# A change to a kernel

A Trainium2 kernel in raw Bass. Each change is traced through the code before it is run; then its result is given, and at the end why.

## The inputs

From the reference program:

~~~python
D_MODEL = 1024
BATCH = 1
SEQ = 512
DEPTH = 1
CHUNK = 64
MEM_LEN = 256
MIX_DIM = D_MODEL
GLA_HEADS = 4
GLA_DV = MIX_DIM // 2 // GLA_HEADS
GLA_DK = GLA_DV // 2
GLA_GATE_RANK = 16
GLA_TAU = 16.0
SB_HEADS = 8
SB_HD = MIX_DIM // 2 // SB_HEADS
SB_BLOCK = 128
MEM_HEADS = 4
MEM_HD = D_MODEL // MEM_HEADS
N_EXPERTS = 32
TOP_K = 4
D_EXPERT = D_MODEL
SWIGLU_LIMIT = 7.0
SWIGLU_ALPHA = 1.702
EXPERT_BLOCK = 128
EPS = 1e-5
Q_G = GLA_HEADS * GLA_DK
V_G = GLA_HEADS * GLA_DV
SB_W = SB_HEADS * SB_HD
IN_SPLITS = (Q_G, Q_G, V_G, GLA_GATE_RANK, V_G, SB_W, SB_W, SB_W)
IN_DIM = sum(IN_SPLITS)
IN_OFFSETS = tuple(int(v) for v in np.cumsum(IN_SPLITS)[:-1])
kernel_name = "hybrid_gla_stickbreak_moe_block"
_drawn_inputs = setup_inputs
def setup_inputs(seed: int = 0) -> dict:
    key = jax.random.key(seed)
    ks = jax.random.split(key, 24)
    def nrm(k, shape, scale):
        return jax.random.normal(k, shape, jnp.float32) * scale
    def gain(k, shape):
        return 1.0 + 0.05 * jax.random.normal(k, shape, jnp.float32)
    L = DEPTH
    return {
        'x': nrm(ks[0], (BATCH, SEQ, D_MODEL), 1.0),
        'mem': nrm(ks[1], (BATCH, MEM_LEN, D_MODEL), 1.0),
        'g_mix': gain(ks[2], (L, D_MODEL)),
        'w_in': nrm(ks[3], (L, D_MODEL, IN_DIM), D_MODEL ** -0.5),
        'w_gla_gate': nrm(ks[4], (L, GLA_GATE_RANK, Q_G), GLA_GATE_RANK ** -0.5),
        'b_gla_gate': nrm(ks[5], (L, Q_G), 0.5),
        'g_gla_head': gain(ks[6], (L, GLA_DV)),
        'w_out': nrm(ks[7], (L, MIX_DIM, D_MODEL), MIX_DIM ** -0.5),
        'g_mem_q': gain(ks[8], (L, D_MODEL)),
        'g_mem_kv': gain(ks[9], (L, D_MODEL)),
        'w_mq': nrm(ks[10], (L, D_MODEL, MEM_HEADS * MEM_HD), D_MODEL ** -0.5),
        'w_mk': nrm(ks[11], (L, D_MODEL, MEM_HEADS * MEM_HD), D_MODEL ** -0.5),
        'w_mv': nrm(ks[12], (L, D_MODEL, MEM_HEADS * MEM_HD), D_MODEL ** -0.5),
        'w_mo': nrm(ks[13], (L, MEM_HEADS * MEM_HD, D_MODEL), (MEM_HEADS * MEM_HD) ** -0.5),
        'g_ffn': gain(ks[14], (L, D_MODEL)),
        'w_router': nrm(ks[15], (L, D_MODEL, N_EXPERTS), D_MODEL ** -0.5),
        'b_router': nrm(ks[16], (L, N_EXPERTS), 0.01),
        'w_gu': nrm(ks[17], (L, N_EXPERTS, D_MODEL, 2 * D_EXPERT), D_MODEL ** -0.5),
        'b_gu': nrm(ks[18], (L, N_EXPERTS, 2 * D_EXPERT), 0.02),
        'w_down': nrm(ks[19], (L, N_EXPERTS, D_EXPERT, D_MODEL), D_EXPERT ** -0.5),
        'b_down': nrm(ks[20], (L, N_EXPERTS, D_MODEL), 0.02),
        'g_final': gain(ks[21], (D_MODEL,)),
    }
def setup_inputs(seed=0):
    import zlib
    import numpy as np
    out = dict(_drawn_inputs(seed))
    spreads = {}
    factors = {'b_gu': 5.846, 'b_down': 6.682}
    for name, (base, spread) in spreads.items():
        noise = np.random.default_rng([zlib.crc32(name.encode()), seed]).standard_normal(out[name].shape)
        drawn = base * np.exp(spread * noise) if base else spread * noise
        out[name] = __import__('jax').numpy.asarray(drawn.astype(out[name].dtype))
    for name, factor in factors.items():
        out[name] = (out[name] * factor).astype(out[name].dtype)
    return out
~~~

## The kernel

This version passes the check below. Parts that the changes do not touch are left out, as marked.

~~~python
from contextlib import ExitStack
import numpy as np
import concourse.bass as bass
from concourse import mybir
F32 = mybir.dt.float32
F32R = mybir.dt.float32r
I32 = mybir.dt.int32
U32 = mybir.dt.uint32
ALU = mybir.AluOpType
ACT = mybir.ActivationFunctionType
AX = mybir.AxisListType
P = 128
T = 512
TT = T // P
D = 1024
KT = D // P
M = 256
MT_ = M // P
# ... lines 19 to 24 left out
E = 32
K = 4
C = 80
CS = 64
CX = 32
CP = CS + CX
STATIC = 2
BIG = 16
BASE_PAIRS = (E - STATIC) // 2
OVER_BLOCKS = (T - CS) // CS
MORE = 32
# ... lines 36 to 42 stand in the diff
class Banks:
    def __init__(self):
        self.names, self.bank, self.taker, self.before = [], {}, {}, {}
        self.last, self.next = {}, 0
    def add(self, name, taker, pool=tuple(range(8))):
        b = pool[self.next % len(pool)]
        self.next += 1
        self.before[name] = self.last.get(b)
        self.last[b] = name
        self.names.append(name)
        self.bank[name], self.taker[name] = b, taker
# ... lines 54 to 101 left out
        for half in range(2):
# ... lines 103 to 129 left out
SB_SEG = [(0, 0, 0), (1, 0, 512), (2, 0, 896), (2, 256, 1152)]
SB_COLS = 1280
def build(nc, x, mem, g_mix, w_in, w_gla_gate, b_gla_gate, g_gla_head, w_out, g_mem_q, g_mem_kv,
          w_mq, w_mk, w_mv, w_mo, g_ffn, w_router, b_router, w_gu, b_gu, w_down, b_down, g_final,
# ... lines 134 to 140 stand in the diff
        def sem(name):
            return ctx.enter_context(nc.semaphore(name))
        ring = sb("ring", [P, 6, 4096])
        scratch = ring[:, 4:6, :].rearrange("p a b -> p (a b)")
        x_at = nc.sbuf_base
        ring_at = x_at - 4 * 6 * 4096
        X = sb("X", [P, TT, D])
        a_at = nc.sbuf_base
        A = sb("A", [P, 4096])
        h_at = nc.sbuf_base
        H = sb("H", [P, KT, T])
# ... lines 152 to 155 left out
        vg_at = nc.sbuf_base
        VGb = sb("VGb", [P, 2048])
        RGb = sb("RGb", [P, 2048])
        STb = sb("STb", [P, 2048])
# ... lines 160 to 166 stand in the diff
        neg_tri = sb("neg_tri", [P, P])
        neg_ones = sb("neg_ones", [P, P])
        chunk_after = sb("chunk_after", [P, P])
        before = sb("before", [P, P])
# ... lines 171 to 202 left out
        vm = STb[:, :].rearrange("p (i d) -> p i d", i=MT_)
# ... lines 204 to 211 left out
        pick_rank = QGb[:, 544:560]
# ... lines 213 to 220 left out
        pad_row = QGb[:, 972:973]
        neg_slot = QGb[:, 973:974]
        b_rt = QGb[:, 976:1008]
# ... lines 224 to 230 stand in the diff
        gates_T = STb[P - E:P, 1536:2048]
        bias_rows = H[P - E:P, 6:8, :].rearrange("p a b -> p (a b)")
        no_rows = H[0:P - E, 6:8, :].rearrange("p a b -> p (a b)")
        no_gates = STb[0:P - E, 1536:2048]
        sums = [QGb[:, 320 + 48 * b:368 + 48 * b] for b in range(2)]
# ... lines 236 to 250 left out
        pick_slot = QGb[:, 744:760]
        pick_has = QGb[:, 760:776]
# ... lines 253 to 275 stand in the diff
        gl_rows = [A[:, 0:1536], VGb[:, 0:1536]]
        gate_t = [A[:, 1536:2304], RGb[:, 0:768]]
# ... lines 278 to 285 stand in the diff
        scratch_r = ring_r[:, 4:6, :].rearrange("p a b -> p (a b)")
        sb_hi = [scratch_r[:, 2560 * b:2560 * b + SB_COLS] for b in range(2)]
        sb_lo = [scratch_r[:, 2560 * b + SB_COLS:2560 * b + 2 * SB_COLS] for b in range(2)]
        neg_tri_r = nc.alloc_sbuf_tensor_at("neg_tri_r", [P, P], F32R, offset=tri_at)
# ... lines 290 to 298 left out
        km_lo = nc.alloc_sbuf_tensor_at("km_lo", [P, KT, M], F32R, offset=v_at)
        vm_hi = nc.alloc_sbuf_tensor_at("vm_hi", [P, MT_, D], F32R, offset=vg_at)
        vm_lo = nc.alloc_sbuf_tensor_at("vm_lo", [P, MT_, D], F32R, offset=vg_at + 16384)
# ... lines 302 to 308 stand in the diff
        psum = ctx.enter_context(nc.psum_tensor("psum", [P, 8, 512], F32))
        def bank(name):
            return psum[:, plan.bank[name], :]
        s_const = sem("constants_built")
        s_x = [sem(f"x_tile_loaded_{i}") for i in range(TT)]
# ... lines 314 to 330 left out
        s_gfin = sem("g_final_loaded")
# ... lines 332 to 366 left out
        s_pthi = sem("turned_probs_hi_ready")
# ... lines 368 to 375 stand in the diff
        s_picks = sem("picks_ready")
        s_gatee = sem("gates_by_expert_ready")
        s_upto = sem("pick_counts_summed")
        s_onehot = sem("tile_pick_onehots_ready")
# ... lines 380 to 401 left out
        s_yhi = sem("item_y_hi_ready")
# ... lines 403 to 412 stand in the diff
        s_xfin = sem("last_item_rows_added")
# ... lines 414 to 416 left out
        class Chain:
            def __init__(self, engine, semaphore):
                self.engine, self.sem, self.n = engine, semaphore, 0
            def inc(self, ins):
                self.n += 1
                ins.then_inc(self.sem, 1)
            def wait(self):
                self.engine.wait_ge(self.sem, self.n)
            def link(self, ins):
                self.inc(ins)
                self.wait()
        def wait_filled(eng, name):
            eng.wait_ge(s_full, plan.filled(name))
# ... lines 430 to 498 left out
        def _(sp):
            for part in range(4):
                ks = slice(2 * part, 2 * part + 2)
                sp.dma_start(xT[:, ks, :], x_t[:, ks, :]).then_inc(s_xT[part], 16)
                sp.dma_start(slot(0)[:, ks, :], w_q[:, ks, :]).then_inc(s_q[part] if part < 3 else s_w[0], 16)
            for n, (s, src, after) in enumerate(LOADS):
                if n == X_AGAIN:
                    for i in range(TT):
                        wait_filled(sp, ("rg", 3))
                        sp.dma_start(X[:, i, :], x[0, i * P:(i + 1) * P, :]).then_inc(s_x[i], 16)
                if after is not None:
                    wait_filled(sp, after)
                if n == 0:
                    continue
                if n == 1:
                    for u in range(2):
                        ks = slice(4 * u, 4 * u + 4)
                        sp.dma_start(slot(s)[:, ks, :], src[:, ks, :]).then_inc(s_w[s] if u else s_khalf, 16)
                    for i in range(TT):
                        sp.dma_start(x_first[:, i, :], x[0, i * P:(i + 1) * P, :]).then_inc(s_x[i], 16)
                    continue
                if n == 2:
                    sp.dma_start(w_glr[:, :, :], cols(w_in, GLR, 16)).then_inc(s_small, 16)
                    sp.dma_start(w_gate[0:16, :], w_gla_gate[0, :, :]).then_inc(s_small, 16)
                    sp.dma_start(w_gate[16:32, :], w_gla_gate[0, :, :]).then_inc(s_small, 16)
                    sp.dma_start(w_gate[32:33, :], b_gla_gate[0:1, :]).then_inc(s_small, 16)
                sp.dma_start(slot(s), src).then_inc(s_w[s], 16)
                if n == 2:
                    sp.dma_start(bguT[:, :, :], b_gu_t).then_inc(s_bgu, 16)
            def load_gu(e, c):
# ... lines 529 to 537 stand in the diff
            for i in range(TT):
                sp.wait_ge(s_xn, TT + i + 1)
                sp.dma_start(rows_dram[i * P:(i + 1) * P, :], xn[:, i, :]).then_inc(s_rowsout, 16)
            for c in range(2):
                wait_filled(sp, SLOT_FREED[c // 2])
                load_down(0, c)
            sp.wait_ge(s_xrow, 16)
            wait_filled(sp, SLOT_FREED[1])
# ... lines 546 to 552 stand in the diff
            sp.wait_ge(s_items, 1)
            pairs = sp.value_load(pairs_less_1_i[0:1, 0:1], min_val=BASE_PAIRS - 1, max_val=MAX_PAIRS - 1) + 1
            def item(t):
                return sp.value_load(item_expert[0:1, bass.ds(t, 1)], min_val=0, max_val=E - 1)
            def load_item_gu(t, e):
                for c in range(4):
                    sp.wait_ge(s_gused, 4 * t - 4 + c + 1)
                    load_gu(e, c)
            def load_item_down(t, e):
                for c in range(4):
                    sp.wait_ge(s_dused, 4 * t - 4 + c + 1)
                    load_down(e, c)
            with sp.Fori(1, pairs + 1) as i:
                load_item_gu(2 * i, item(2 * i))
                load_item_down(2 * i - 1, item(2 * i - 1))
                load_item_gu(2 * i + 1, item(2 * i + 1))
# ... lines 569 to 580 stand in the diff
            sp.wait_ge(s_out, 16 * len(FINAL))
        @block.tensor
        def _(pe):
            mm = nc.tensor.matmul
# ... lines 585 to 665 left out
            def fill(g):
# ... lines 667 to 736 left out
            def sb_seg(h, i, skip=0):
                bk, col, _ = SB_SEG[i]
                n = T - (i + skip) * P
                return psum[:, 3 * (h % 2) + bk, col + skip * P:col + skip * P + n]
            def sb_scores(p):
                for i in range(TT):
                    for u in range(2):
                        r = 64 * u
                        last = mm(sb_seg(u, i), lhsT=ksT[r:r + 64, p, i * P:(i + 1) * P],
                                  rhs=qsT[r:r + 64, p, i * P:T], start=SB_SEG[i][1] == 0, stop=True,
                                  skip_group_check=True)
                last.then_inc(s_sbz, 1)
            def sb_suffix(h):
                pe.wait_ge(s_sblo, h + 1)
                for part in (sb_hi[h % 2], sb_lo[h % 2]):
                    for i in range(TT):
                        for i2 in range(i, TT):
                            o = SB_SEG[i2][2]
                            last = mm(sb_seg(h, i, i2 - i), lhsT=(neg_tri_r if i2 == i else neg_ones_r)[:, :],
                                      rhs=part[:, o:o + T - i2 * P], start=False, stop=True,
                                      skip_group_check=True)
                last.then_inc(s_sbsuf, 1)
            def sb_out(p):
                b = begin(("av", p))
                pe.wait_ge(s_sbam, 2 * p + 2)
                for i in range(TT):
                    o = SB_SEG[i][2]
                    for u in range(2):
                        r, c = 64 * u, (2 * p + u) * 64
                        last = mm(b[r:r + 64, i * P:T], lhsT=vs[:, i, c:c + 64],
                                  rhs=sb_w[u][:, o:o + T - i * P], start=i == 0, stop=i == TT - 1,
                                  skip_group_check=True)
# ... lines 769 to 789 left out
            def out_part(i, f, first, last):
                for j, (a, b) in enumerate(((0, 0), (0, 1), (1, 0))):
                    ins = mm(bank(("y1", i, 0)), lhsT=(MIX_lo if a else H_hi)[:, f, i * P:(i + 1) * P],
                             rhs=chunk_part("out0", b)[:, f, :], start=first and j == 0, stop=last and j == 2,
                             skip_group_check=True)
# ... lines 795 to 930 left out
            def route_table(i):
                b = begin(("table",)) if i == 0 else bank(("table",))
                if i == TT - 1:
# ... lines 934 to 940 stand in the diff
            def route_gates():
                b = begin(("tgate",))
                for i in range(TT):
                    if i % 2 == 0:
# ... lines 945 to 951 stand in the diff
                i = step[1]
# ... lines 953 to 984 left out
            SET = ((3, 4, 5), (0, 1, 2))
            Y = 5
            SPREAD = ((6, 7), (3, 4), (6, 7), (6, 7))
            LAST_BANKS = ((0, 1), (3, 4), (6, 7), (5, 2))
            LAST_Y = 2
            def x_transpose(t, b, big):
                n = C if big else CS
                per = 4 if big else KT
                for k in range(KT):
                    last = nc.tensor.transpose(psum[:, SET[b][k // per], (k % per) * n:(k % per + 1) * n],
                                               x_rows[0:n, k * P:(k + 1) * P], ident[0:n, 0:n])
# ... lines 996 to 1018 stand in the diff
                for k2 in range(2):
# ... lines 1020 to 1038 left out
            def gate_lin(t, b, big, more=True, spreads=False, bias=False, extras=None):
# ... lines 1040 to 1043 left out
                for c in range(4):
# ... lines 1045 to 1047 left out
                    def before_last():
                        if not spreads:
                            return
                        if c == 0 and big:
                            pe.wait_ge(s_yrow, extras)
                        if c == 2:
# ... lines 1054 to 1058 left out
                            pe.wait_ge(s_radd, 2 * t - 5)
                        if c == 3:
                            pe.wait_ge(s_radd, 2 * t - 3)
# ... lines 1062 to 1113 left out
            def down(t, b, big, extra_to=SET[1][2], spreads=False):
                def tile_free():
                    if spreads:
                        pe.wait_ge(s_radd, 2 * t)
# ... lines 1118 to 1140 left out
            gate_lin(1, 1, True)
# ... lines 1142 to 1148 stand in the diff
            wait_emptied(pe, ("gatesT",))
            down(0, 0, True, extra_to=SPREAD[0][0])
# ... lines 1151 to 1153 left out
            pairs = pe.value_load(pairs_less_1_i[0:1, 0:1], min_val=BASE_PAIRS - 1, max_val=MAX_PAIRS - 1) + 1
# ... lines 1155 to 1178 left out
            def tile_free():
                pe.wait_ge(s_radd, 2 * t)
# ... lines 1181 to 1188 left out
            def tiles_free():
                pe.wait_ge(s_radd, 2 * t + 1)
# ... lines 1191 to 1203 left out
        def _(act):
# ... lines 1205 to 1208 left out
            def took(name, ins):
                assert plan.taker[name] == "act"
                ch_took[0] += 1
                assert plan.emptied(name) == ch_took[0], name
                ins.then_inc(s_act_took, 1)
# ... lines 1214 to 1267 left out
            def fill(g):
# ... lines 1269 to 1413 left out
            for hp in range(2):
                for i in range(TT):
                    act.wait_ge(s_smax, TT * hp + i + 1)
                    b = bank(("sc", i, hp))
                    for u in range(2):
                        h = 2 * hp + u
                        c = 4 * i + h
                        ins = go(probs[:, i, h, :], b[:, u * 256:(u + 1) * 256], ACT.Exp,
                                 bias=neg_max[:, c:c + 1], accum_out=row_sum[:, c:c + 1])
# ... lines 1423 to 1526 left out
        def _(dve):
# ... lines 1528 to 1530 left out
            def took(name, ins):
                assert plan.taker[name] == "dve"
                n_took[0] += 1
                assert plan.emptied(name) == n_took[0], name
                ins.then_inc(s_dve_took, 1)
# ... lines 1536 to 1619 left out
            def fill(g):
# ... lines 1621 to 1846 left out
            def over_picks(a, n):
                return a.unsqueeze(2).broadcast_to([P, K, n])
            def choose(i):
# ... lines 1850 to 1863 left out
                v.tensor_single_scalar(neg_v0[:, i:i + 1], top_v[:, i, 0:1], -1.0, ALU.mult).then_inc(s_negv, 1)
# ... lines 1865 to 1880 left out
            def sum_gates(i):
                tile = slice(K * i, K * i + K)
                ch.wait()
                v.reduce_sum(gate_e[:, i, :], pick_rhs[:, tile, 2 * E:3 * E].rearrange("p k e -> p e k"), AX.X)\
                    .then_inc(s_gatee, 1)
            def rank(i):
                tile = slice(K * i, K * i + K)
                wait_filled(dve, ("rk", i))
                ch.wait()
                took(("rk", i), v.tensor_tensor(oh_rank, onehot[:, tile, :],
                                                bank(("rk", i))[:, 0:E].unsqueeze(1).broadcast_to([P, K, E]),
# ... lines 1892 to 1899 stand in the diff
            h3_out(0)
# ... lines 1901 to 1915 left out
            choose(3)
# ... lines 1917 to 1924 stand in the diff
            def first_rows(ins):
                ins.then_inc(s_first, 1)
# ... lines 1927 to 1941 stand in the diff
            wait_filled(dve, ("count",))
            took(("count",), v.tensor_copy(count, bank(("count",))[:, 0:E]))
# ... lines 1944 to 1948 left out
            def overflow():
# ... lines 1950 to 1974 left out
                for n in range(5):
                    a, o = sums[n % 2], 16 - 2 ** n
                    to = sums[(n + 1) % 2][:, 16:48] if n < 4 else over_upto
# ... lines 1978 to 2005 left out
            def overflow_rows():
                ch.wait()
# ... lines 2008 to 2010 left out
                for i in range(TT):
                    tile = slice(K * i, K * i + K)
                    ch.inc(v.tensor_scalar(over_rhs[:, tile, MORE:2 * MORE], in_more[:, tile, :],
                                           tok_less[:, i:i + 1], None, ALU.mult))
# ... lines 2015 to 2029 stand in the diff
            dve.sem_inc(s_radd, 1)
# ... lines 2031 to 2033 left out
                def link(self, ins):
                    self.n += 1
                    ins.then_inc(s_mstep, 1)
                    dve.wait_ge(s_mstep, STEPS * self.t + self.n)
                def finish(self):
                    assert self.n == STEPS
            BANK = (3, 0)
            def xT_out(t, b, big):
                dve.wait_ge(s_xt, t + 1)
                if not isinstance(t, int) or t > 1:
# ... lines 2044 to 2053 stand in the diff
                    ins = v.tensor_tensor(xs[b][:, :, 0:CS], psum[:, BANK[b], :].rearrange("p (k c) -> p k c", k=KT),
                                          gains.broadcast_to([P, KT, CS]), ALU.mult)
# ... lines 2056 to 2058 left out
            def column(t):
                return dve.value_load(item_col[0:1, bass.ds(t, 1)], min_val=0, max_val=COLS - 1)
# ... lines 2061 to 2063 left out
            def add_bias(b, u, to, big):
                bias = bias_col[b][:, 8 * u:8 * u + 8].rearrange("p (h b) -> p b h", h=2).unsqueeze(3)
# ... lines 2066 to 2068 left out
                if big:
                    turned = psum[:, BANK[b] + 2, :].rearrange("p (b u h c) -> p u b h c", b=4, u=2, h=2)
# ... lines 2071 to 2075 left out
            def activate(st, t, b, big):
# ... lines 2077 to 2084 left out
                add_bias(b, 1, lin, big).then_inc(s_ltt, 1)
# ... lines 2086 to 2089 left out
                v.scalar_tensor_tensor(gate, lin, 1.0, gate, ALU.add, ALU.mult).then_inc(s_sact, 1)
            def slot_tokens(b):
                for h in range(2):
                    at = slice(h * CS, h * CS + CS)
# ... lines 2094 to 2110 stand in the diff
                    half = h if b == 0 else 1 - h
                    ins = v.scalar_tensor_tensor(y_lo[at, half, :], psum[at, bank, :], gate_col[b][at, :],
                                                 y_hi[at, half, :].bitcast(F32), ALU.mult, ALU.subtract)
                ins.then_inc(s_ylo, 1)
            SPREAD_AT = (6, 3, 6, 6)
            def add_tile(t, i):
                dve.wait_ge(s_rsc, 2 * t + i + 1)
                banks = psum[:, SPREAD_AT[i]:SPREAD_AT[i] + 2, :].rearrange("p a b -> p (a b)")
                v.tensor_tensor(X[:, i, :], X[:, i, :], banks, ALU.add)\
                    .then_inc(s_radd, 1)
# ... lines 2121 to 2129 stand in the diff
            gates_out()
            overflow()
            xT_out(1, 1, True)
            dve.wait_ge(s_bgu, 16)
# ... lines 2134 to 2139 left out
            pairs = dve.value_load(pairs_less_1_i[0:1, 0:1], min_val=BASE_PAIRS - 1, max_val=MAX_PAIRS - 1) + 1
            xT_out(2, 0, False)
            overflow_out()
# ... lines 2143 to 2157 stand in the diff
                return t
            def pair(i):
# ... lines 2160 to 2165 left out
                y_out(t, 0, False)
                columns(st, t + 1, 1, expert(t + 1), column(t + 1))
# ... lines 2168 to 2173 stand in the diff
            xT_out(2 * pairs + 1, 1, False)
            t = small(pairs)
# ... lines 2176 to 2178 left out
            columns(st, t + 1, 1, expert(t + 1), column(t + 1))
            activate(st, t + 1, 1, False)
            st.finish()
# ... lines 2182 to 2197 stand in the diff
                o = half * 512
                dve.wait_ge(s_lastp, n + 1)
                v.tensor_tensor(X[:, i, o:o + 512], X[:, i, o:o + 512], psum[:, bank, :], ALU.add).then_inc(s_xfin, 1)
            def final_rows(n):
                i, a, b = FINAL[n]
                dve.wait_ge(s_fss, i + 1)
                v.scalar_tensor_tensor(xn[:, i, a:b], X[:, i, a:b], rstd[:, i:i + 1], g_fin[:, a:b], ALU.mult,
                                       ALU.mult).then_inc(s_fout, 1)
            for n in range(6):
                add_last(n)
            dve.wait_ge(s_gfin, 16)
# ... lines 2209 to 2214 left out
        def _(pool):
# ... lines 2216 to 2226 left out
            ch.wait()
            def keep(tile, cmp, cm, step, base=0):
                ch.inc(g.affine_select(out=tile, in_=tile, compare_op=cmp, fill=0.0, base=base,
                                       pattern=[[step, P]], channel_multiplier=cm))
# ... lines 2231 to 2234 left out
            ch.wait()
# ... lines 2236 to 2239 left out
            def mask(buf):
                for i in range(TT):
                    o = SB_SEG[i][2]
                    ins = g.affine_select(out=buf[:, o:o + P], in_=buf[:, o:o + P], compare_op=ALU.is_gt,
                                          fill=0.0, base=0, pattern=[[1, P]], channel_multiplier=-1)
# ... lines 2245 to 2252 left out
            for p in range(PAIRS):
                for h in (2 * p, 2 * p + 1):
                    pool.wait_ge(s_sba, h + 1)
                    mask(sb_w[h % 2]).then_inc(s_sbam, 1)
# ... lines 2257 to 2271 stand in the diff
            ch.inc(g.iota(item_col[:, E:COLS], pattern=[[1, MORE]], base=E, channel_multiplier=0))
# ... lines 2273 to 2285 stand in the diff
                pool.wait_ge(s_xt, t)
                g.tensor_copy(gather_idx[0:slots, :], src_row[0:slots, bass.ds(col, 1)]).then_inc(s_gidx, 1)
                pool.wait_ge(s_rowsout, 16 * TT)
                pool.wait_ge(s_gidx, t - 1)
                g.indirect_dma_start(out=x_rows[0:slots, :], out_offset=None, in_=rows_dram[:, :],
# ... lines 2291 to 2304 stand in the diff
            ch.link(g.memset(x_rows, 0.0))
# ... lines 2306 to 2310 left out
            rows_in(2, column(2), CS)
# ... lines 2312 to 2328 stand in the diff
def kernel(**inputs):
# ... lines 2330 to 2352 left out
~~~

## The check

Each version is built for the chip and then run in the instruction-level simulator with its race detector on. The run must end, and the outputs must be finite and agree with the reference within bounds. A version can fail by a data race, a semaphore race, a deadlock, NaN or inf, wrong values, a read of memory that it has not written, or a refusal by the build. The simulator fills memory that was never written with NaN and refuses most reads of bytes that still belong to an earlier tile.

## Change 1, to the kernel above

~~~diff
--- before.py
+++ after.py
@@ -36,7 +36,6 @@
 MAX_ITEMS = E + MORE
 MAX_PAIRS = (MAX_ITEMS - STATIC) // 2
 COLS = MAX_ITEMS
-PADS = C
 LIMIT = 7.0
 ALPHA = 1.702
 QG, KG, VG, GLR, RG, QS, KS, VS = 0, 256, 512, 1024, 1040, 1552, 2064, 2576
@@ -134,7 +133,6 @@
           x_t, w_q, gain_cols, b_gu_t, out):
     plan = plan_banks()
     rows_dram = nc.dram_tensor("rows_scratch", [T, D], F32).ap()
-    acc_dram = nc.dram_tensor("acc_scratch", [T + PADS, D], F32).ap()
     with ExitStack() as ctx:
         def sb(name, shape, dt=F32):
             return ctx.enter_context(nc.sbuf_tensor(name, shape, dt))
@@ -160,7 +158,6 @@
         q_at = nc.sbuf_base
         QGb = sb("QGb", [P, 1024])
         KDb = sb("KDb", [P, 1024])
-        tab_at = nc.sbuf_base
         w_glr_r = sb("w_glr_split", [P, KT, 32], F32R)
         ident = sb("ident", [P, P])
         tri_at = nc.sbuf_base
@@ -224,7 +221,7 @@
         h3T = [RGb[:, 1024 * b:1024 * b + 1024].rearrange("p (k t) -> p k t", k=KT) for b in range(2)]
         pick_rhs = STb[:, 0:16 * 3 * E].rearrange("p (n c) -> p n c", n=16)
         onehot = pick_rhs[:, :, 0:E]
-        in_slot = [a[:, 384 * b:384 * b + K * C].rearrange("p (n c) -> p n c", n=K)
+        in_slot = [a[:, K * CP * b:K * CP * (b + 1)].rearrange("p (n c) -> p n c", n=K)
                    for a in (VSb, RGb) for b in range(2)]
         oh_rank = VSb[:, 768:896].rearrange("p (n e) -> p n e", n=K)
         gate_e = VSb[:, 896:1024].rearrange("p (i e) -> p i e", i=TT)
@@ -253,23 +250,22 @@
         pick_cap = QGb[:, 776:792]
         pick_past = QGb[:, 792:808]
         oh_over = RGb[:, 1536:2048].rearrange("p (n e) -> p n e", n=16)
-        over_slot = RGb[:, 0:16 * C].rearrange("p (n c) -> p n c", n=16)
-        acc_f = KDb[0:C, COLS:2 * COLS]
-        extra_row = KDb[0:C - CS, 2 * COLS:3 * COLS].bitcast(I32)
-        src_row = KDb[0:C, 3 * COLS:4 * COLS].bitcast(I32)
+        over_slot = RGb[:, 0:16 * CP].rearrange("p (n c) -> p n c", n=16)
+        acc_f = KDb[0:CP, COLS:2 * COLS]
+        src_row = KDb[0:CP, 3 * COLS:4 * COLS].bitcast(I32)
         item_expert = KDb[:, 320:320 + MAX_ITEMS].bitcast(I32)
         item_col = KDb[:, 384:384 + MAX_ITEMS].bitcast(I32)
         pairs_less_1_i = KDb[:, 448:449].bitcast(I32)
         gather_idx = KDb[0:C, 449:450].bitcast(I32)
-        scatter_idx = KDb[0:C - CS, 450:451].bitcast(I32)
-        col_row = [KDb[:, 600 + 4 * n:604 + 4 * n] for n in range(2)]
-        gate_col, tok_col, extra_gate = [[a[:, n:n + 1] for a in col_row] for n in range(3)]
+        second_copy = KDb[:, 450:451]
+        col_row = [KDb[:, 600 + 5 * n:605 + 5 * n] for n in range(2)]
+        gate_col, tok_col, extra_gate, extra_gate_2, extra_tok = [[a[:, n:n + 1] for a in col_row] for n in range(5)]
+        tab = KDb[:, 616:616 + 5 * COLS].rearrange("p (e q) -> p e q", e=COLS)
         bias_col = [KDb[:, 456 + 16 * n:472 + 16 * n] for n in range(2)]
-        iota_c = KDb[:, 488:488 + C]
-        bonus = KDb[:, 568:600]
+        iota_c = KDb[:, 488:488 + CP]
+        bonus = KDb[:, 944:976]
         x_rows = H[0:C, 0:2, :].rearrange("p a b -> p (a b)")
-        y_extra = H[0:C - CS, 2:4, :].rearrange("p a b -> p (a b)")
-        g_fin = H[:, 4:6, :].rearrange("p a b -> p (a b)")
+        g_fin = ring[:, 4, 0:D]
         fl = MIX[:, :, :].rearrange("p a b -> p (a b)")
         xs = [fl[:, KT * CP * n:KT * CP * (n + 1)].rearrange("p (k c) -> p k c", k=KT) for n in range(2)]
         over_rhs = fl[:, 2 * KT * CP:2 * KT * CP + 16 * 3 * MORE].rearrange("p (n c) -> p n c", n=16)
@@ -278,8 +274,6 @@
         lin_t = [A[:, 2304:3072], RGb[:, 768:1536]]
         sig_t = [A[:, 3072:3840], STb[:, 0:768]]
         iota_tok = VGb[:, 1536:2048]
-        no_sums = KDb[:, 0:D]
-        sums_at_end = [gu_half for s in (4, 5) for gu_half in (ring[:, s, 0:D], ring[:, s, 2 * D:3 * D])]
         bias_gates = STb[:, 1536:2048]
         bias_rhs = H[:, 6:8, :].rearrange("p a b -> p (a b)")
         ring_r = nc.alloc_sbuf_tensor_at("ring_split", [P, 6, 4096], F32R, offset=ring_at)
@@ -302,7 +296,11 @@
         pT_hi = scratch_r[:, 4096:8192].rearrange("p (h m t) -> p h m t", h=MEM_HEADS, m=MT_)
         pT_lo = nc.alloc_sbuf_tensor_at("pT_lo", [P, MEM_HEADS, MT_, T], F32R, offset=a_at)
         mT_lo = nc.alloc_sbuf_tensor_at("mT_lo", [P, KT, M], F32R, offset=q_at)
-        tab = nc.alloc_sbuf_tensor_at("slot_table", [P, COLS, 4], F32, offset=tab_at)
+        y_ex, y_ex_first = [nc.alloc_sbuf_tensor_at(name, [P, 256], F32R, offset=h_at + at)
+                            for name, at in (("y_ex", 4096), ("y_ex_first", 8192))]
+        y_ex_hi = nc.alloc_sbuf_tensor_at("y_ex_hi", [P, 256], F32R, offset=h_at + 5120)
+        slot_ex, slot_ex_first = [nc.alloc_sbuf_tensor_at(name, [P, T], F32R, offset=h_at + at)
+                                  for name, at in (("slot_ex", 6144), ("slot_ex_first", 9216))]
         y_hi, y_lo, slot_tok = [nc.alloc_sbuf_tensor_at(name, [P, 2, 512], F32R, offset=at)
                                 for name, at in (("y_hi", v_at), ("y_lo", v_at + 4096),
                                                  ("slot_tok", mix_at + 4 * 1536))]
@@ -368,8 +366,6 @@
         s_smax = sem("score_max_ready")
         s_prob = sem("probs_normalized")
         s_rowsout = sem("rows_stored")
-        s_accinit = sem("extra_sums_zeroed")
-        s_zero = sem("zero_rows_built")
         s_x2b = sem("residual_with_bias_ready")
         s_negv = sem("top_value_negated")
         s_gexp = sem("gate_exp_ready")
@@ -403,10 +399,9 @@
         s_ylo = sem("item_y_lo_ready")
         s_oh = sem("item_slot_tokens_ready")
         s_yrow = sem("extra_y_rows_ready")
+        s_yexhi = sem("extra_y_second_copies_hi_ready")
         s_rsc = sem("token_tile_spread")
         s_radd = sem("token_tile_added")
-        s_sidx = sem("scatter_index_ready")
-        s_scat = sem("extra_rows_added")
         s_mstep = sem("item_dve_step")
         s_toki = sem("token_numbers_built")
         s_lastp = sem("last_item_rows_spread")
@@ -529,9 +524,6 @@
                 sp.dma_start(gu_w(c), gu_rows(e, c)).then_inc(s_m[4 + c], 16)
             def load_down(e, c):
                 sp.dma_start(down_w(c), down_rows(e, c)).then_inc(s_m[c], 16)
-            sp.wait_ge(s_zero, 1)
-            for i in range(TT):
-                sp.dma_start(acc_dram[i * P:(i + 1) * P, :], no_sums).then_inc(s_accinit, 16)
             for c in range(4):
                 wait_filled(sp, SLOT_FREED[GU_SLOT[c]])
                 load_gu(0, c)
@@ -546,7 +538,6 @@
             for c in range(2, 4):
                 load_down(0, c)
             sp.dma_start(bias_rows, b_down[0]).then_inc(s_bd, 16)
-            sp.dma_start(g_fin, g_final.rearrange("(a d) -> a d", a=1).broadcast_to([P, D])).then_inc(s_gfin, 16)
             for c in range(4):
                 sp.wait_ge(s_gused, c + 1)
                 load_gu(1, c)
@@ -569,12 +560,9 @@
                 load_item_down(2 * i, item(2 * i))
             d = item(2 * pairs + 1)
             for c in range(4):
-                if c == 2:
-                    sp.wait_ge(s_scat, 16 * pairs + 16)
-                    for i in range(TT):
-                        sp.dma_start(sums_at_end[i], acc_dram[i * P:(i + 1) * P, :]).then_inc(s_x[i], 16)
                 sp.wait_ge(s_gused, 8 * pairs + 4 + c + 1)
                 sp.dma_start(last_down_w(c), down_rows(d, c)).then_inc(s_m[4 + c], 16)
+            sp.dma_start(g_fin, g_final.rearrange("(a d) -> a d", a=1).broadcast_to([P, D])).then_inc(s_gfin, 16)
             for n, (i, a, b) in enumerate(FINAL):
                 sp.wait_ge(s_fout, n + 1)
                 sp.dma_start(out[0, i * P:(i + 1) * P, a:b], xn[:, i, a:b]).then_inc(s_out, 16)
@@ -934,7 +922,7 @@
                     keep_clock(5)
                 pe.wait_ge(s_onehot, i + 1)
                 for k in range(K):
-                    last = mm(b[0:C, 0:2 * E], lhsT=in_slot[i][:, k, :], rhs=pick_rhs[:, K * i + k, 0:2 * E],
+                    last = mm(b[0:CP, 0:2 * E], lhsT=in_slot[i][:, k, :], rhs=pick_rhs[:, K * i + k, 0:2 * E],
                               start=i == 0 and k == 0, stop=i == TT - 1 and k == K - 1)
                 if i == TT - 1:
                     done(last)
@@ -945,7 +933,7 @@
                         keep_clock(5)
                     pe.wait_ge(s_gatee, i + 1)
                     for k in range(K):
-                        last = mm(b[0:C, 0:E], lhsT=in_slot[i][:, k, :], rhs=pick_rhs[:, K * i + k, 2 * E:3 * E],
+                        last = mm(b[0:CP, 0:E], lhsT=in_slot[i][:, k, :], rhs=pick_rhs[:, K * i + k, 2 * E:3 * E],
                                   start=i == 0 and k == 0, stop=i == TT - 1 and k == K - 1)
                 done(last)
             def route(step):
@@ -996,23 +984,32 @@
                 last.then_inc(s_xt, 1)
             def no_wait():
                 pass
-            def spread_half(i, half, bank, stop=True):
+            def spread_half(i, half, bank):
                 for term, y in enumerate((y_hi, y_lo)):
                     last = mm(psum[:, bank, :], lhsT=slot_tok[:, half, i * P:(i + 1) * P], rhs=y[:, half, :],
-                              start=term == 0, stop=stop and term == 1)
+                              start=term == 0, stop=term == 1)
                 return last
-            def spread_tile(i, stop=True):
+            def spread_tile(i):
                 for half in range(2):
-                    last = spread_half(i, half, SPREAD[i][half], stop)
+                    spread_half(i, half, SPREAD[i][half])
+            def spread_extra(i, slots, y):
+                for q in (0, 2, 1, 3):
+                    rows_q = slice(CX * q, CX * q + CX)
+                    last = mm(psum[:, SPREAD[i][q // 2], (q % 2) * 256:(q % 2) * 256 + 256],
+                              lhsT=slots[rows_q, i * P:(i + 1) * P], rhs=y[rows_q, :], start=False, stop=True,
+                              skip_group_check=True)
                 return last
             def spread_bias(i):
                 for half in range(2):
                     last = mm(psum[:, SPREAD[i][half], :], lhsT=bias_gates[:, i * P:(i + 1) * P],
-                              rhs=bias_rhs[:, half * 512:half * 512 + 512], start=False, stop=True)
+                              rhs=bias_rhs[:, half * 512:half * 512 + 512], start=False, stop=True,
+                              skip_group_check=True)
                 return last
             def spread(i, bias):
-                last = spread_tile(i, stop=not bias)
+                spread_tile(i)
+                last = spread_extra(i, slot_ex, y_ex)
                 if bias:
+                    spread_extra(i, slot_ex_first, y_ex_first)
                     last = spread_bias(i)
                 last.then_inc(s_rsc, 1)
             def gate_lin_main(b, c, before_last=no_wait, before_second=no_wait):
@@ -1142,7 +1139,7 @@
             x_transpose(2, 0, False)
             pe.wait_ge(s_over, 1)
             for n in range(16):
-                last = mm(psum[0:C, SET[0][1], 0:3 * MORE], lhsT=over_slot[:, n, :], rhs=over_rhs[:, n, :],
+                last = mm(psum[0:CP, SET[0][1], 0:3 * MORE], lhsT=over_slot[:, n, :], rhs=over_rhs[:, n, :],
                           start=n == 0, stop=n == 15)
             last.then_inc(s_overt, 1)
             wait_emptied(pe, ("tgate",))
@@ -1892,8 +1889,8 @@
                                                 ALU.mult))
                 dve.wait_ge(s_dve_took, n_took[0])
                 ch.link(v.reduce_sum(pick_rank[:, tile], oh_rank, AX.X))
-                v.tensor_tensor(in_slot[i], iota_c.unsqueeze(1).broadcast_to([P, K, C]),
-                                over_picks(pick_rank[:, tile], C), ALU.is_equal).then_inc(s_onehot, 1)
+                v.tensor_tensor(in_slot[i], iota_c.unsqueeze(1).broadcast_to([P, K, CP]),
+                                over_picks(pick_rank[:, tile], CP), ALU.is_equal).then_inc(s_onehot, 1)
             for i in range(TT):
                 add_residual("y2", i, 0)
             add_residual("y2", 0, 1)
@@ -1917,8 +1914,8 @@
             rank(3)
             def rows_out(b, at, num, ready):
                 dst = slice(at, at + num)
-                occ, row = (b[0:C, q * num:(q + 1) * num] for q in range(2))
-                ch.link(v.tensor_scalar(acc_f[:, dst], occ, neg_slot[0:C, :], pad_row[0:C, :], ALU.mult, ALU.add))
+                occ, row = (b[0:CP, q * num:(q + 1) * num] for q in range(2))
+                ch.link(v.tensor_scalar(acc_f[:, dst], occ, neg_slot[0:CP, :], pad_row[0:CP, :], ALU.mult, ALU.add))
                 ready(v.tensor_tensor(src_row[:, dst], acc_f[:, dst], row, ALU.add))
                 ch.link(v.tensor_tensor(acc_f[:, dst], acc_f[:, dst], row, ALU.add))
                 return dst
@@ -1927,15 +1924,22 @@
             wait_filled(dve, ("table",))
             ch.wait()
             dst = rows_out(bank(("table",)), 0, E, first_rows)
-            took(("table",), v.tensor_copy(extra_row[:, dst], acc_f[CS:C, dst]))
+            def column_of(at, num, dst, q):
+                return tab[at:at + num, dst, q:q + 1].rearrange("p e o -> p (e o)")
             def tokens_out(dst):
                 for h in range(2):
-                    ch.inc(v.tensor_copy(tab[h * CS:h * CS + CS, dst, 1:2].rearrange("p e o -> p (e o)"), acc_f[0:CS, dst]))
+                    ch.inc(v.tensor_copy(column_of(h * CS, CS, dst, 1), acc_f[0:CS, dst]))
+                for q in range(3):
+                    ch.inc(v.tensor_copy(column_of(q * CX, CX, dst, 4), acc_f[CS:CP, dst]))
+                return v.tensor_copy(column_of(3 * CX, CX, dst, 4), acc_f[CS:CP, dst])
             def gates_of(b, dst):
-                for h in range(2):
-                    ch.inc(v.tensor_copy(tab[h * CS:h * CS + CS, dst, 0:1].rearrange("p e o -> p (e o)"), b[0:CS, :]))
-                return v.tensor_copy(tab[0:C - CS, dst, 2:3].rearrange("p e o -> p (e o)"), b[CS:C, :])
-            tokens_out(dst)
+                for q in range(4):
+                    ch.inc(v.tensor_copy(column_of(q * CX, CX, dst, 2), b[CS:CP, :]))
+                    ch.inc(v.tensor_scalar(column_of(q * CX, CX, dst, 3), b[CS:CP, :], second_copy[0:CX, :], None,
+                                           ALU.mult))
+                ch.inc(v.tensor_copy(column_of(0, CS, dst, 0), b[0:CS, :]))
+                return v.tensor_copy(column_of(CS, CS, dst, 0), b[0:CS, :])
+            took(("table",), tokens_out(dst))
             for i in (2, 3):
                 weigh(i)
                 sum_gates(i)
@@ -2015,15 +2019,14 @@
                 ch.inc(v.tensor_tensor(over_rhs[:, :, 2 * MORE:3 * MORE], in_more,
                                        gate4.rearrange("p i k -> p (i k)").unsqueeze(2)
                                        .broadcast_to([P, 16, MORE]), ALU.mult))
-                v.tensor_tensor(over_slot, iota_c.unsqueeze(1).broadcast_to([P, 16, C]),
-                                pick_slot.unsqueeze(2).broadcast_to([P, 16, C]), ALU.is_equal)\
+                v.tensor_tensor(over_slot, iota_c.unsqueeze(1).broadcast_to([P, 16, CP]),
+                                pick_slot.unsqueeze(2).broadcast_to([P, 16, CP]), ALU.is_equal)\
                     .then_inc(s_over, 1)
             def overflow_out():
                 dve.wait_ge(s_overt, 1)
                 b = psum[:, 4, :]
                 dst = rows_out(b, E, MORE, ch.inc)
-                ch.inc(v.tensor_copy(extra_row[:, dst], acc_f[CS:C, dst]))
-                tokens_out(dst)
+                ch.inc(tokens_out(dst))
                 ch.link(gates_of(b[:, 2 * MORE:3 * MORE], dst))
                 dve.sem_inc(s_overdone, 1)
             STEPS = 5
@@ -2044,10 +2047,12 @@
                     dve.wait_ge(s_gused, 4 * t - 4)
                 gains = gcols[:, 3 * KT:4 * KT].unsqueeze(2)
                 if big:
+                    turned = [psum[:, BANK[b] + u, 0:4 * C].rearrange("p (k c) -> p k c", k=4) for u in range(2)]
                     for u in range(2):
-                        ins = v.tensor_tensor(xs[b][:, 4 * u:4 * u + 4, 0:C],
-                                              psum[:, BANK[b] + u, 0:4 * C].rearrange("p (k c) -> p k c", k=4),
-                                              gains[:, 4 * u:4 * u + 4, :].broadcast_to([P, 4, C]), ALU.mult)
+                        v.tensor_tensor(xs[b][:, 4 * u:4 * u + 4, 0:C], turned[u],
+                                        gains[:, 4 * u:4 * u + 4, :].broadcast_to([P, 4, C]), ALU.mult)
+                        ins = v.tensor_tensor(xs[b][:, 4 * u:4 * u + 4, C:CP], turned[u][:, :, CS:C],
+                                              gains[:, 4 * u:4 * u + 4, :].broadcast_to([P, 4, C - CS]), ALU.mult)
                         if isinstance(t, int) and t == 0 and u == 0:
                             ins.then_inc(s_xhalf, 1)
                 else:
@@ -2094,17 +2099,16 @@
                     ins = v.tensor_scalar(slot_tok[at, h if b == 0 else 1 - h, :], iota_tok[at, :], tok_col[b][at, :], None,
                                           ALU.is_equal)
                 ins.then_inc(s_oh, 1)
-            def y_out(t, b, big, bank=5, extra=2):
+            def slot_tokens_extra(b, to):
+                return v.tensor_scalar(to[:, :], iota_tok, extra_tok[b], None, ALU.is_equal)
+            def y_out(t, b, big, bank=5, extra=2, extras=None, y_ex=y_ex):
                 if big:
                     dve.wait_ge(s_dused, 4 * t + 4)
-                    if not isinstance(t, int):
-                        dve.wait_ge(s_scat, 8 * t + 8)
-                    elif t > 0:
-                        dve.wait_ge(s_scat, 16 * t)
-                    for q in range(4):
-                        ins = v.tensor_scalar(y_extra[:, q * 256:q * 256 + 256], psum[CX * q:CX * q + C - CS, extra, 0:256],
-                                              extra_gate[b][0:C - CS, :], None, ALU.mult)
-                    ins.then_inc(s_yrow, 1)
+                    v.tensor_scalar(y_ex_hi[:, :], psum[:, extra, 0:256], extra_gate_2[b], None, ALU.mult)\
+                        .then_inc(s_yexhi, 1)
+                    dve.wait_ge(s_yexhi, extras)
+                    v.scalar_tensor_tensor(y_ex[:, :], psum[:, extra, 0:256], extra_gate[b],
+                                           y_ex_hi[:, :].bitcast(F32), ALU.mult, ALU.subtract).then_inc(s_yrow, 1)
                 dve.wait_ge(s_yhi, t + 1)
                 for h in range(2):
                     at = slice(h * CS, h * CS + CS)
@@ -2121,9 +2125,6 @@
             def add_tiles(t):
                 for i in range(3):
                     add_tile(t, i)
-            for b in range(2):
-                ch.inc(v.memset(xs[b][:, :, C:CP], 0.0))
-            ch.wait()
             xT_out(0, 0, True)
             v.memset(no_rows, 0.0)
             ch.link(v.memset(no_gates, 0.0))
@@ -2143,15 +2144,17 @@
             st = Steps(1)
             columns(st, 1, 1, 1, 1)
             dve.wait_ge(s_toki, 1)
-            y_out(0, 0, True, extra=6)
+            y_out(0, 0, True, extra=6, extras=1, y_ex=y_ex_first)
             activate(st, 1, 1, True)
             st.finish()
             slot_tokens(0)
+            slot_tokens_extra(0, slot_ex_first)
+            slot_tokens_extra(1, slot_ex)
             slot_tokens(1)
             def small(i):
                 t = 2 * i
                 st = Steps(t)
-                y_out(t - 1, 1, True)
+                y_out(t - 1, 1, True, extras=i + 1)
                 columns(st, t, 0, expert(t), column(t))
                 activate(st, t, 0, False)
                 st.finish()
@@ -2168,6 +2171,7 @@
                 activate(st, t + 1, 1, True)
                 st.finish()
                 slot_tokens(0)
+                slot_tokens_extra(1, slot_ex)
                 slot_tokens(1)
             with dve.Fori(1, pairs) as i:
                 pair(i)
@@ -2182,16 +2186,12 @@
             slot_tokens(0)
             slot_tokens(1)
             y_out(t, 0, False)
-            for i in range(TT):
-                dve.wait_ge(s_x[i], 48)
-                dve.wait_ge(s_radd, 2 * t + 1)
-                v.tensor_tensor(X[:, i, :], X[:, i, :], sums_at_end[i], ALU.add).then_inc(s_radd, 1)
             for half in range(2):
                 dve.wait_ge(s_yhi, t + 2 + half)
                 at = slice((1 - half) * CS, (2 - half) * CS)
                 v.scalar_tensor_tensor(y_lo[at, half, :], psum[at, 2, :], gate_col[1][at, :],
                                        y_hi[at, half, :].bitcast(F32), ALU.mult, ALU.subtract).then_inc(s_ylo, 1)
-            dve.wait_ge(s_radd, 2 * t + 5)
+            dve.wait_ge(s_radd, 2 * t + 1)
             def add_last(n):
                 i, half = LAST_ORDER[n]
                 bank = ((0, 1), (3, 4), (6, 7), (5, 2))[i][half]
@@ -2257,15 +2257,14 @@
                 for h in (2 * p + 2, 2 * p + 3):
                     if h < SB_HEADS:
                         mask_softplus(h)
-            wait_filled(pool, ("vm", 1, 1))
-            g.memset(no_sums, 0.0).then_inc(s_zero, 1)
             wait_filled(pool, ("y2", 0, 0))
-            pool.wait_ge(s_accinit, 16 * TT)
             ch.inc(g.memset(tab[:, :, :], 0.0))
             imp = dict(allow_small_or_imprecise_dtypes=True)
             ch.inc(g.iota(iota_e, pattern=[[1, E]], base=0, channel_multiplier=0, **imp))
             ch.inc(g.iota(iota_o, pattern=[[1, 32]], base=0, channel_multiplier=0, **imp))
-            ch.inc(g.iota(iota_c, pattern=[[1, C]], base=0, channel_multiplier=0, **imp))
+            ch.inc(g.iota(iota_c[:, 0:C], pattern=[[1, C]], base=0, channel_multiplier=0, **imp))
+            ch.inc(g.iota(iota_c[:, C:CP], pattern=[[1, CP - C]], base=CS, channel_multiplier=0, **imp))
+            ch.inc(g.memset(second_copy, 1.0))
             ch.inc(g.iota(tok_less, pattern=[[P, TT]], base=-T, channel_multiplier=1, **imp))
             ch.inc(g.iota(pad_row, pattern=[[0, 1]], base=T, channel_multiplier=1, **imp))
             ch.inc(g.iota(bonus, pattern=[[-1, E]], base=E, channel_multiplier=0, **imp))
@@ -2273,13 +2272,15 @@
             ch.wait()
             ch.inc(g.memset(bonus[:, 0:1], 2.0 ** 17))
             ch.inc(g.memset(bonus[:, 1:2], 2.0 ** 16))
+            ch.inc(g.affine_select(out=second_copy, in_=second_copy, compare_op=ALU.is_ge, fill=0.0,
+                                   base=CS - C, pattern=[[0, 1]], channel_multiplier=1))
             ch.link(g.iota(neg_slot, pattern=[[0, 1]], base=0, channel_multiplier=-1, **imp))
             pool.sem_inc(s_const, 1)
             def first_gather(t):
                 if t > 0:
                     pool.wait_ge(s_xt, t)
                 g.indirect_dma_start(out=x_rows, out_offset=None, in_=rows_dram[:, :],
-                                     in_offset=bass.IndirectOffsetOnAxis(src_row[:, t:t + 1], 0),
+                                     in_offset=bass.IndirectOffsetOnAxis(src_row[0:C, t:t + 1], 0),
                                      bounds_check=T - 1, oob_is_err=False)\
                     .then_inc(s_xrow, 16)
             def rows_in(t, col, slots):
@@ -2291,14 +2292,6 @@
                                      in_offset=bass.IndirectOffsetOnAxis(gather_idx[0:slots, :], 0),
                                      bounds_check=T - 1, oob_is_err=False)\
                     .then_inc(s_xrow, 16)
-            def rows_add(n, col):
-                pool.wait_ge(s_yrow, n + 1)
-                g.tensor_copy(scatter_idx, extra_row[:, bass.ds(col, 1)]).then_inc(s_sidx, 1)
-                pool.wait_ge(s_accinit, 16 * TT)
-                pool.wait_ge(s_sidx, n + 1)
-                g.indirect_dma_start(out=acc_dram[:, :],
-                                     out_offset=bass.IndirectOffsetOnAxis(scatter_idx, 0),
-                                     in_=y_extra, in_offset=None, compute_op=ALU.add).then_inc(s_scat, 16)
             def column(t):
                 return pool.value_load(item_col[0:1, bass.ds(t, 1)], min_val=0, max_val=COLS - 1)
             wait_filled(pool, ("y2", 3, 1))
@@ -2312,17 +2305,12 @@
             g.iota(iota_tok, pattern=[[1, T]], base=0, channel_multiplier=0, **imp).then_inc(s_toki, 1)
             pool.wait_ge(s_overdone, 1)
             rows_in(3, column(3), C)
-            rows_add(0, 0)
             rows_in(4, column(4), CS)
-            rows_add(1, 1)
             pairs = pool.value_load(pairs_less_1_i[0:1, 0:1], min_val=BASE_PAIRS - 1, max_val=MAX_PAIRS - 1) + 1
             with pool.Fori(2, pairs) as i:
                 rows_in(2 * i + 1, column(2 * i + 1), C)
                 rows_in(2 * i + 2, column(2 * i + 2), CS)
-                rows_add(i, column(2 * i - 1))
             rows_in(2 * pairs + 1, column(2 * pairs + 1), CS)
-            rows_add(pairs, column(2 * pairs - 1))
-            pool.wait_ge(s_scat, 16 * pairs + 16)
 _INS = ["x", "mem", "g_mix", "w_in", "w_gla_gate", "b_gla_gate", "g_gla_head", "w_out", "g_mem_q",
         "g_mem_kv", "w_mq", "w_mk", "w_mv", "w_mo", "g_ffn", "w_router", "b_router", "w_gu", "b_gu",
         "w_down", "b_down", "g_final"]
~~~

### Trace

1. Hunks in order.
- `PADS`, `acc_dram`, `tab_at`, `y_extra`, `extra_row`, `scatter_idx`, `no_sums`, `sums_at_end` go, with `s_accinit`, `s_zero`, `s_sidx`, `s_scat`.
- `in_slot`, `over_slot`, `iota_c`, `acc_f`, `src_row` widen from 80 to `CP` = 96. `tab` moves into `KDb`, five fields. `bonus` moves; `second_copy` is new.
- `g_fin` moves to `ring[:, 4, 0:D]`. `y_ex`, `y_ex_hi`, `y_ex_first`, `slot_ex`, `slot_ex_first` are placed in `H`.
- SP: accumulator traffic gone, `g_fin` load last.
- PE: route tables with 96 rows; `spread_extra` added.
- DVE: tables, second copies in `xs`, new `y_out`, `slot_tokens_extra`; final sums removed.
- Pool: zeroing and `rows_add` removed, new iota, memset and select.

2. Do the `KDb` columns collide? `COLS` = 32+32 = 64. `acc_f` 64:128, `src_row` 192:256, item arrays 320:448, singles 448 to 450, `bias_col` 456:488, `iota_c` 488:584, `col_row` 600:610, `tab` 616:936, `bonus` 944:976. All are disjoint and end below 1024. Definitions on lines 236-250 are left out. The old memset of the whole `KDb`, read by DMA until `s_accinit`, shows that it was idle before the Pool table block.

3. Does losing `wait_filled(pool, ("vm", 1, 1))` expose `KDb` to readers of `mT_lo`? `wait_filled(pool, ("y2", 0, 0))` stays in front of the first write. `y2` is the later product on the same PE stream, and the Trainium skill's TensorE page says matmuls complete in program order. That line closes it.

4. Other widened buffers. `in_slot` is 4*96 = 384, so b=0,1 give 0:384 and 384:768; in VSb it ends where `oh_rank` begins at 768. In RGb, `over_slot` is 16*96 = 1536, ending where `oh_over` starts. `over_slot` now covers all of `lin_t[1]`; that is rewritten by `activate(st, 1, 1, True)`, which follows `overflow_out()` and its `dve.wait_ge(s_overt, 1)`. Closed.

5. `H` bytes: `x_rows` 0:4096, `y_ex` 4096:5120, `y_ex_hi` 5120:6144, `slot_ex` 6144:8192, `y_ex_first` 8192:9216, `slot_ex_first` 9216:11264, `bias_rows` from 12288. Disjoint; the old `y_extra` and `g_fin` vacated those bytes.

6. Routing values. `iota_c` is 0..79, then 64..79 again. A pick of rank 70 sets columns 70 and 86. In the table, row 86 has occ=1: -86+512+86 = 512, plus (token-512) = token. Empty rows give 512+p, never equal to `iota_tok`, and as a gather index beyond `T - 1`. `src_row[0:C, ...]` keeps the gather at 80 rows. Good.

7. Masks: the select tests p-16 >= 0, so `second_copy[0:32]` is 0 for 0..15 and 1 for 16..31. `gates_of` fills four quadrants with `b[CS:CP, :]`, and field 3 only on second copies. The scalar lies in SBUF while the tensor is in PSUM, so there are not two SBUF tensor inputs. `tokens_out` writes field 4 at 0, 32, 64, 96.

8. Is the last `tokens_out` copy, not on `ch`, read without a wait? It carries `took(("table",), ...)`. The later `took(("count",), ...)` result is consumed by overflow, whose waits are left out; in the overflow call the copy goes through `ch.inc`, then `ch.link`. No unordered reader is visible.

9. `xs`: the big case writes 0:80 and 80:96 from `turned[u][:, :, CS:C]`, 16 columns into `CP - C` = 16. This replaces the removed memset, so no column stays unwritten. `s_xhalf` rides on the second instruction of u=0, behind the first on the DVE queue, which the skill's PSUM page calls strict FIFO.

10. `y_out`: `y_ex_hi` = rounded psum*gate on second copies, else 0. `y_ex` = psum*gate - hi: the rounded whole on first copies, the remainder on second ones. The sum restores the value. `extras`: item 0 waits for 1, `small(1)` for 2, `small(i)` for i+1, the last for pairs+1; one `s_yexhi` increment precedes each. No deadlock.
Are all 128 rows of the extra bank written? `down` is left out; the formerly zeroed `xs` columns and 768 = 8*96 gate columns suggest 32 output rows per quadrant.

11. Ordering for PE. `y_ex` precedes `y_lo` with `s_ylo`; `slot_ex` lies between two `slot_tokens`, the second raising `s_oh`. In `pair`, `slot_tokens(0)` stands before the `slot_ex` write and overwrites `slot_tok`, which the same spread reads, so whatever guards `slot_tok` guards `slot_ex`. Those spread waits are in part left out.

12. `spread_extra`: q=0,2,1,3 use row groups 0, 64, 32, 96; targets are bank 0 left, bank 1 left, bank 0 right, bank 1 right. `y` quadrant q holds model columns 256q, which matches. `spread_half` has opened both banks with `start`, so bits are set everywhere and `start=False` adds. Operands are 32x128 and 32x256 F32R, legal starts.
Could q=0 and q=1, different row tiles, write one bank together? The Trainium skill's PSUM page says that different row tiles may not access one bank at once. Its TensorE page says small-K matmuls on distinct row groups start about 4 ns apart. Nothing but the q=2 matmul separates q=0 from q=1. This stays open as a hazard of the chip; whether the checker models overlap between two writes of one in-order engine is not shown.

13. `g_fin` in ring slot 4. Could it overlay `last_down_w`? `sums_at_end[0]` occupied the same `ring[:, 4, 0:D]` while the last down weights were loaded and used, so these are disjoint. It is issued after `s_gused` reaches 8*pairs+8, all gate chunks of the last item. `s_gfin` still guards the reader.

14. End counts. One initial `s_radd` plus 4 per pair gives 4*pairs+1 = 2t+1 at t=2*pairs; the four sum additions are gone, so the wait falls from 2t+5 to 2t+1. Met. The last pair of items is small, so `spread_half` without extras loses nothing; every odd big item is covered by `y_ex`, item 0 by `y_ex_first` in the bias spread.

15. Removed Pool waits: `gather_idx` reuse is still behind `pool.wait_ge(s_xt, t)`, which implies that the previous gather landed and was transposed. `s_yrow` keeps its PE reader.

16. Weighing: values, counts and spaces close. The riskiest new access is the row-group accumulation in `spread_extra`. Its same-bank writes are issued in order on one engine and interleaved between banks, but nothing printed strictly separates them. Passing is the likelier forecast, with a PSUM conflict as the first failure if there is one.

Verdict before the run: it passes the check (chance of passing: 66 in 100).

### Result

The version failed with a data race.

~~~text
PsumBankConflict: PSUM bank conflict (core 0): PE WRITE(psum) and the earlier PE WRITE(psum) both use PSUM bank 6, partitions 0-31, and nothing orders them: the earlier instruction is PE instruction #2584 and engine PE is only synchronized with PE instructions through #2531. PSUM collision: two Tensor Engine matmuls from different row tiles (stationary operands at SBUF partitions 0 and 32, tiling mode 32x128) write the same PSUM bank quadrant (partitions 0-127 and 0-127) without ordering. The PE array runs different row tiles of one tiling mode concurrently; on trn2 this is NRT error 1004 (PSUM_COLLISION) at 4 or more fp32 columns per matmul and silently wrong sums at 1-2 columns.
Prior Instruction I-3613 :  PE Matmult out=[dt.float32@psum_set+3072:[[4096, 128], [1, 256]]] in=[dt.float32r@y_ex_64_set:[[256, 32], [1, 256]], dt.float32r@slot_ex_67_set:[[512, 32], [1, 128]]] start_tensor_calc=False stop_tensor_calc=True tile_size=(32, 128) tile_position=(0, 0) 
Current Instruction I-3615 :  PE Matmult out=[dt.float32@psum_set+3328:[[4096, 128], [1, 256]]] in=[dt.float32r@y_ex_64_set+8192:[[256, 32], [1, 256]], dt.float32r@slot_ex_67_set+16384:[[512, 32], [1, 128]]] start_tensor_calc=False stop_tensor_calc=True tile_size=(32, 128) tile_position=(32, 0) 
~~~

## Trying a fix

Step 12 found it: instructions I-3613 (position (0, 0), q=0) and I-3615 (position (32, 0), q=1) both write bank 6, unordered. Banks 6 and 7 must each have one row tile: 64 rows per bank, with `y` zero outside each quadrant's own 256 columns.

~~~diff
--- before.py
+++ after.py
@@ -297,9 +297,8 @@
         pT_lo = nc.alloc_sbuf_tensor_at("pT_lo", [P, MEM_HEADS, MT_, T], F32R, offset=a_at)
         mT_lo = nc.alloc_sbuf_tensor_at("mT_lo", [P, KT, M], F32R, offset=q_at)
-        y_ex, y_ex_first = [nc.alloc_sbuf_tensor_at(name, [P, 256], F32R, offset=h_at + at)
-                            for name, at in (("y_ex", 4096), ("y_ex_first", 8192))]
-        y_ex_hi = nc.alloc_sbuf_tensor_at("y_ex_hi", [P, 256], F32R, offset=h_at + 5120)
+        y_ex, y_ex_first = [nc.alloc_sbuf_tensor_at(name, [P, 512], F32R, offset=h_at + at)
+                            for name, at in (("y_ex", 4096), ("y_ex_first", 6144))]
         slot_ex, slot_ex_first = [nc.alloc_sbuf_tensor_at(name, [P, T], F32R, offset=h_at + at)
-                                  for name, at in (("slot_ex", 6144), ("slot_ex_first", 9216))]
+                                  for name, at in (("slot_ex", 8192), ("slot_ex_first", 10240))]
         y_hi, y_lo, slot_tok = [nc.alloc_sbuf_tensor_at(name, [P, 2, 512], F32R, offset=at)
                                 for name, at in (("y_hi", v_at), ("y_lo", v_at + 4096),
@@ -994,8 +993,8 @@
                     spread_half(i, half, SPREAD[i][half])
             def spread_extra(i, slots, y):
-                for q in (0, 2, 1, 3):
-                    rows_q = slice(CX * q, CX * q + CX)
-                    last = mm(psum[:, SPREAD[i][q // 2], (q % 2) * 256:(q % 2) * 256 + 256],
-                              lhsT=slots[rows_q, i * P:(i + 1) * P], rhs=y[rows_q, :], start=False, stop=True,
+                for half in range(2):
+                    rows_h = slice(CS * half, CS * half + CS)
+                    last = mm(psum[:, SPREAD[i][half], :],
+                              lhsT=slots[rows_h, i * P:(i + 1) * P], rhs=y[rows_h, :], start=False, stop=True,
                               skip_group_check=True)
                 return last
@@ -2105,9 +2104,14 @@
                 if big:
                     dve.wait_ge(s_dused, 4 * t + 4)
-                    v.tensor_scalar(y_ex_hi[:, :], psum[:, extra, 0:256], extra_gate_2[b], None, ALU.mult)\
-                        .then_inc(s_yexhi, 1)
+                    parts = [(slice(CX * q, CX * q + CX), slice((q % 2) * 256, (q % 2) * 256 + 256)) for q in range(4)]
+                    for at, to in parts:
+                        ins = v.tensor_scalar(y_ex[at, to], psum[at, extra, 0:256], extra_gate_2[b][at, :], None,
+                                              ALU.mult)
+                    ins.then_inc(s_yexhi, 1)
                     dve.wait_ge(s_yexhi, extras)
-                    v.scalar_tensor_tensor(y_ex[:, :], psum[:, extra, 0:256], extra_gate[b],
-                                           y_ex_hi[:, :].bitcast(F32), ALU.mult, ALU.subtract).then_inc(s_yrow, 1)
+                    for at, to in parts:
+                        ins = v.scalar_tensor_tensor(y_ex[at, to], psum[at, extra, 0:256], extra_gate[b][at, :],
+                                                     y_ex[at, to].bitcast(F32), ALU.mult, ALU.subtract)
+                    ins.then_inc(s_yrow, 1)
                 dve.wait_ge(s_yhi, t + 1)
                 for h in range(2):
@@ -2145,4 +2149,6 @@
             columns(st, 1, 1, 1, 1)
             dve.wait_ge(s_toki, 1)
+            ch.inc(v.tensor_single_scalar(y_ex[:, :], iota_tok, 0.0, ALU.mult))
+            ch.link(v.tensor_single_scalar(y_ex_first[:, :], iota_tok, 0.0, ALU.mult))
             y_out(0, 0, True, extra=6, extras=1, y_ex=y_ex_first)
             activate(st, 1, 1, True)
~~~

Rows 0 to 63 now write only `SPREAD[i][0]`, rows 64 to 127 only `SPREAD[i][1]`, so no bank meets two row tiles; `sb_scores` already splits banks so. The four buffers fill bytes 4096 to 12288 of `H`, just below `bias_rows`. The high part is now subtracted in place, and the zeros precede every use. Remaining risks are the reuse of `y_ex` and `slot_ex`, whose guards are likely in left-out lines, and a fault the first one hid. Chance of passing: 77 in 100.

The patched version passed the check.

The run confirms that one 64-row tile per bank passes; the patched version was not run on a chip. It cures the fault and adds no wait between the row tiles; its one new wait is the `ch.link` after the zeroing on DVE. "must each have one row tile" is too strong: an ordering wait between the tiles would also serve. Given up are the four-way split and full-height second-copy writes. The forecast's remark on reuse guards guesses at left-out lines. No other printed place needs mending.

## Why change 1 failed

The Trainium skill's PSUM page decides it: different row tiles of one tiling mode may not write one bank × quadrant at the same time, and disjoint columns do not help. Before the change no `spread_extra` existed; these banks' printed spread matmuls took full 128-row operands, and extra rows went through `rows_add`. A chip can meet the fault too: the page measured error 1004 for such writes at this width.

The trace in hindsight. Step 12 asked the right question, named the very pair and cited the bank rule, then left it open because "whether the checker models overlap between two writes of one in-order engine is not shown". Step 16 then leaned on "issued in order on one engine and interleaved between banks". Program order is no guard between different row tiles of one tiling mode writing one bank × quadrant, by the PSUM page's own measurement. The printed loop holds no wait, so the facts of step 12 already decided the race, and the verdict should have been a failure. The patched version keeps both `start=False` accumulation and queue order, and passes with one row tile per bank.

To carry over. When a change splits a matmul's contraction into row tiles at partitions 0, 32, 64 or 96, list the PSUM bank and quadrants for each tile: two different row tiles of one tiling mode writing one bank × quadrant need an explicit ordering, and program order or disjoint columns do not supply it.
